# A change to a kernel

A Trainium2 kernel in Tile for eight cores. Each change is traced through the code before it is run; then its result is given, and at the end why.

## The inputs

From the reference program:

~~~python
D_MODEL = 2048
BATCH = 1
SEQ = 512
DEPTH = 1
MIX_WIDTH = D_MODEL
HG_DK = 128
HG_DV = 128
HG_HEADS = (MIX_WIDTH // 2) // HG_DV
HG_K = HG_HEADS * HG_DK
HG_V = HG_HEADS * HG_DV
GDN_DK = 128
GDN_DV = 128
GDN_HEADS = (MIX_WIDTH - HG_V) // GDN_DV
GDN_K = GDN_HEADS * GDN_DK
GDN_V = GDN_HEADS * GDN_DV
CONV_W = 4
CHUNK = 64
D_FF = 4 * D_MODEL
N_DIR = 2
EPS = 1e-6
IN_SPLITS = (HG_K, HG_K, HG_K, HG_V, HG_V,
             GDN_K, GDN_K, GDN_V, GDN_V,
             N_DIR * GDN_HEADS, N_DIR * GDN_HEADS)
IN_COLS = sum(IN_SPLITS)
kernel_name = "hymba_style_hgrn2_gated_deltanet_encoder_layer"
_first_inputs = setup_float32
_narrow_inputs = setup_float32
~~~

## The kernel

This version passes the check below. Parts that the changes do not touch are left out, as marked.

~~~python
from contextlib import ExitStack
import numpy as np
import ml_dtypes
import concourse.bass as bass
import concourse.tile as tile
from concourse import mybir
ALL8 = ("core_a", "core_b", "hbm")
GROUPS = [list(range(8))]
BF = mybir.dt.bfloat16
F32 = mybir.dt.float32
U8 = mybir.dt.uint8
ACT = mybir.ActivationFunctionType
ALU = mybir.AluOpType
P, T, D, KT = 128, 512, 2048, 16
EPS = 1e-6
S_HQ, S_HFF, S_HFB, S_HI, S_HG, S_GQ, S_GK, S_GV, S_GZ = range(9)
def input_shard_spec():
    return {
        "hg_lb_logits_fwd": (None, ALL8),
        "hg_lb_logits_bwd": (None, ALL8),
        "gdn_a_log": (None, None, ALL8),
        "gdn_dt_bias": (None, None, ALL8),
# ... lines 23 to 30 left out
def _const_bf():
    return np.eye(P).astype(ml_dtypes.bfloat16)
# ... lines 33 to 47 left out
def kernel(tc, ins, outs):
    nc = tc.nc
    out = outs[0]
    V, S, G, PE = nc.vector, nc.scalar, nc.gpsimd, nc.tensor
# ... lines 52 to 55 left out
    with ExitStack() as top:
        wp = top.enter_context(tc.sbuf_pool(name="wp", bufs=1))
        cp = top.enter_context(tc.sbuf_pool(name="cp", bufs=1))
# ... lines 59 to 64 left out
        NB = {"s": 3, "h": 2, "a": 1}
        def psg(name, shape=(P, 512), dt=F32, tag="s"):
            return pp.tile(list(shape), dt, name=name, tag=tag, bufs=NB[tag])
        def psm(name, shape=(P, 512), dt=F32):
            return pp.tile(list(shape), dt, name=name, tag="mm", bufs=2)
        x = ins["x"]
        rows = cq.tile([64, P], BF, name="rows")
        cbf = cp.tile([P, cbf_np.shape[1]], BF, name="cbf")
        G.dma_start(out=cbf[:], in_=cbf_d[:, :])
        S.dma_start(out=rows[0:8, :], in_=ins["norm1_w"][0, :].rearrange("(a b) -> a b", b=P))
        S.preload_act_table_set("natural_log_exp_and_others")
        xq = winp.tile([P, 2, 1024], BF, name="xq", tag="whg")
# ... lines 77 to 82 left out
        EV = KT * 256 + 32
        pair = {}
        def load_into(t_, si, cuts=(0, KT)):
            wst[si] = t_
            for k0, k1 in zip(cuts[-2::-1], cuts[:0:-1]):
                nc.sync.dma_start(out=t_[:, k0:k1, :], in_=w_in[0, k0 * P:k1 * P, bass.ds(pid * P + si * 1024, P)].rearrange("(k p) c -> p k c", p=P))
        def load_stream(si, cuts=(0, KT)):
            n_ = len(wst)
            if n_ % 2 == 0:
                pair[0] = winp.tile([P, EV], BF, name=f"wpair{n_ // 2}", tag=f"pair{n_ // 2}")
            load_into(pair[0][:, (n_ % 2) * 2048:(n_ % 2) * 2048 + 2048].rearrange("p (k c) -> p k c", c=P), si, cuts)
        load_stream(S_GK)
        wba = winp.tile([P, KT, 32], BF, name="wba", tag="wba")
        scal = cq.tile([P, 4], BF, name="scal")
        rows2 = cq.tile([32, P], BF, name="rows2")
# ... lines 98 to 102 left out
        cu = cq.tile([P, cu_np.shape[1]], U8, name="cu")
        G.dma_start(out=rows2[12:14, :], in_=ins["norm2_w"][0, :].rearrange("(a b) -> a b", b=P))
        G.dma_start(out=rows2[14:15, :], in_=ins["hg_norm_w"][:, :])
        G.dma_start(out=rows2[15:16, :], in_=ins["gdn_norm_w"][:, :])
        G.dma_start(out=rows2[16:18, :], in_=ins["hg_lb_logits_fwd"][:, :])
        G.dma_start(out=rows2[18:20, :], in_=ins["hg_lb_logits_bwd"][:, :])
        mk = cq.tile([P, 3, 2, P], BF, name="mk")
        tri, ntri, neg = [[mk[:, a, d, :] for d in range(2)] for a in range(3)]
        epsc = cp.tile([P, 2], F32, name="epsc")
        V.memset(epsc[:, 0:1], EPS)
        V.memset(epsc[:, 1:2], 128 * EPS)
        ones1 = cq.tile([P, P], BF, name="ones1")
        V.memset(ones1[:], 1.0)
        ones128 = cq.tile([P, P], BF, name="ones128")
        V.memset(ones128[:], 128.0)
        onesm = cp.tile([P, P], BF, name="onesm")
        V.memset(onesm[:], 1.0 / 128)
        zer = cq.tile([P, P], BF, name="zer")
        V.memset(zer[:], 0.0)
        rsF = cq.tile([P, T], BF, name="rsF")
        V.memset(rsF[:], 1.0)
        V.memset(rsF[:].rearrange("p (n c) -> p n c", c=128)[:, :, 0:1], 0.0)
        rsB = cq.tile([P, T], BF, name="rsB")
        V.memset(rsB[:], 1.0)
        V.memset(rsB[:].rearrange("p (n c) -> p n c", c=128)[:, :, 127:128], 0.0)
        def zero_bank(ap_):
            PE.matmul(ap_, zer[:], zer[:].unsqueeze(1).broadcast_to([P, 4, P]), start=True, stop=False, skip_group_check=True)
        hts = [winp.tile([P, 4, 2, 4, P], BF, name=f"ht{a}", tag=f"ht{a}") for a in range(2)]
        KA = [f * 8 + 2 * b + j for b in range(4) for j in range(2) for f in range(2)]
        KO = KA[::-1]
        def hk(kt):
            return hts[(kt % 8) // 4][:, :, kt // 8, kt % 4, :]
        xown8 = cp.tile([P, 8, 256], BF, name="xown8")
        cum = cq.tile([P, 14, 4, 64], U8, name="cum")
        ss1 = cp.tile([P, 4], F32, name="ss1")
        rstd1 = cp.tile([P, 1], F32, name="rstd1")
        junk = xp.tile([P, 1024], BF, name="junk")
        junk2 = xp.tile([P, 1024], BF, name="junk2")
        xs = xp.tile([P, 1024], BF, name="xs")
        vhg = winp.tile([P, 4, P], BF, name="vhg")
        bg = winp.tile([P, 4, 4], F32, name="bg")
        hs = [xp.tile([P, 2, P], BF, name=f"hs{b}") for b in range(4)]
        bgp = psg("bgp", (P, 4, 32), tag="h")
        def bg_mm(a):
            for tt in range(4):
                for kt in KA[4 * a:4 * a + 4]:
                    PE.matmul(bgp[:, tt, :], hk(kt)[:, tt, :], wba[:, kt, :], start=a + tt == 0 and kt == KA[0], stop=kt == KA[-1], skip_group_check=True)
        ET_ = mybir.EngineType
        with tc.collective(replica_groups=GROUPS, shared_outs=[hts[0][:], hts[1][:], xown8[:]], sems=5) as cc, \
# ... lines 152 to 161 left out
            n1T = cq.tile([P, 8], F32, name="n1T")
# ... lines 163 to 167 left out
            for a in range(2):
# ... lines 169 to 171 left out
                for b in (2 * a, 2 * a + 1):
                    V.tensor_tensor(out=hs[b][:], in0=pst[:, 2 * b - 4 * a:2 * b - 4 * a + 2], in1=n1T[:, 2 * b:2 * b + 2].unsqueeze(2).broadcast_to([P, 2, P]), op=ALU.mult)
                    dst = hts[a][:, :, :, 2 * b - 4 * a:2 * b - 4 * a + 2, :].rearrange("p t f j c -> p (t f) j c")
                    inc = cc.remote_dma_broadcast_einops(dst, hs[b][:], remote_sem=cc.sems[b], repeat="R p j c -> S p R j c")
                    cc.wait_inc(cc.sems[b], inc, acquire=[dst])
            V.memset(pair[0][:, 2048:2048 + 3 * 640].rearrange("p (a b) -> p a b", b=640)[:, :, 0:1], 0.0)
            load_stream(S_HFF, (0, 5, 10, KT))
# ... lines 179 to 189 left out
            with tc.issue_after(cum_i.ins):
                inc = cc.remote_dma_broadcast_einops(xown8[:], xq[:].rearrange("p f c -> p (f c)"), remote_sem=cc.sems[4], rearrange="R p (S c) -> S p R c")
                cc.wait_inc(cc.sems[4], inc, acquire=[xown8[:]])
            xown = xown8[:, 0::2, :]
            if True:
# ... lines 195 to 200 left out
                load_into(winp.tile([P, KT, P], BF, name="whg", tag="whg")[:], S_HG)
                wo = wp.tile([P, KT, 256], BF, name="wo")
                nc.sync.dma_start(out=wo[:], in_=ins["w_out"][0].rearrange("(k p) c -> p k c", p=P))
                w1 = wp.tile([P, KT, 1024], BF, name="w1", tag="w1")
                for h in range(4):
                    nc.sync.dma_start(out=w1[:, 4 * h:4 * h + 4, :], in_=ins["w_mlp_in"][0, 512 * h:512 * h + 512, :].rearrange("(k p) c -> p k c", p=P))
                fnw = cp.tile([P, 256], BF, name="fnw")
                nc.sync.dma_start(out=fnw[:], in_=ins["final_norm_w"][0:256].partition_broadcast(P))
        xst.close()
        sp = ph1.enter_context(tc.sbuf_pool(name="sp", bufs=1, reuse_waits="tile"))
        rp2 = psg("rp2", (P, 64), BF, "a")
        PE.transpose(rp2[:, 0:20], rows2[0:20, :], ident[0:20, 0:20])
        cols = cp.tile([P, 20], F32, name="cols")
# ... lines 214 to 216 left out
        CL = -40.0
        def tmp(name, tag, bufs):
            return sp.tile([P, T], F32, name=name, tag=tag, bufs=bufs)
        def proj(si, name, tag, bufs):
            ps = psm(name)
            ko = range(KT - 1, -1, -1)
            for kt in ko:
                PE.matmul(ps[:], wst[si][:, kt, :], hk(kt), start=kt == ko[0], stop=kt == ko[-1])
            u = tmp(name + "_u", tag, bufs)
            with tc.high_priority(2000):
                V.tensor_scalar(u[:], ps[:], CL, None, op0=ALU.max)
            return u
        dg = cq.tile([P, 12, P], BF, name="dg")
        for i in (4, 5, 6, 7, 0, 1, 2, 3, 8, 9, 10, 11):
            V.tensor_scalar(dg[:, i, :], ident, cols[:, i:i + 1], None, op0=ALU.mult)
        def stream(si, name):
            ps = psm(name)
            ko = KA if si == S_GK else KO
            for kt in ko:
                PE.matmul(ps[:], wst[si][:, kt, :], hk(kt), start=kt == ko[0], stop=kt == ko[-1])
            u = sp.tile([P, T + 3], BF, name=name + "_pad", tag="upad", bufs=2)
            G.memset(u[:, 0:2], 0.0)
            G.memset(u[:, T + 2:T + 3], 0.0)
            with tc.high_priority(2000):
                S.copy(u[:, 2:T + 2], ps[:])
            return u
        def conv(u, name, cidx):
            pc = psg(name + "_c", tag="h" if cidx == 0 else "a")
            for j in range(4):
                PE.matmul(pc[:], dg[:, cidx * 4 + j, :], u[:, j:j + T], start=j == 0, stop=j == 3)
            return pc
        def conv_stream(si, name, cidx, outdt, pc=None):
            if pc is None:
                pc = conv(stream(si, name), name, cidx)
            uc, e = (tcb[:, 2, :], tcb[:, 3, :]) if cidx == 0 else (tcb[:, 0, :], tcb[:, 1, :])
            o = uc if outdt == F32 else sp.tile([P, T], outdt, name=name + "_s")[:]
            with tc.high_priority(400):
                V.tensor_scalar(uc, pc[:], CL, None, op0=ALU.max)
                S.activation(e, uc, ACT.Exp, scale=-1.0)
                S.activation(e, e, ACT.Ln, bias=1.0)
                S.activation(e, e, ACT.Exp, scale=-1.0)
                V.tensor_tensor(out=o, in0=uc, in1=e, op=ALU.mult)
            return o, e
        def l2n(oe, name, ones, eps):
            o, rn = oe
            sq = sp.tile([P, T], BF, name=name + "_sq", tag="sq", bufs=2)
            S.activation(sq[:], o, ACT.Square)
            pn = psg(name + "_n", tag="h")
            PE.matmul(pn[:], ones[:], sq[:], start=True, stop=True)
            S.activation(rn, pn[:], ACT.Ln, bias=eps)
            S.activation(rn, rn, ACT.Exp, scale=-0.5)
            r = sp.tile([P, T], BF, name=name + "_nb")
            V.tensor_tensor(out=r[:], in0=o, in1=rn, op=ALU.mult)
            return r
        gk_u = sp.tile([P, T + 3], BF, name="gk_pad", tag="upad", bufs=2)
# ... lines 272 to 275 left out
        with tc.manual_schedule(engines={ET_.PE, ET_.Activation, ET_.DVE}):
            dl = sp.tile([P, 2], F32, name="dl")
            V.tensor_tensor(out=dl[:], in0=cols[:, 16:20:2], in1=cols[:, 17:20:2], op=ALU.subtract)
            V.tensor_scalar(dl[:], dl[:], CL, None, op0=ALU.max)
            lbt = sp.tile([P, 2], F32, name="lbt")
            S.activation(lbt[:], dl[:], ACT.Exp, scale=-1.0)
            S.activation(lbt[:], lbt[:], ACT.Ln, bias=1.0)
            nlk = sp.tile([P, 2], F32, name="nlk")
# ... lines 284 to 296 left out
        tcb = winp.tile([P, 4, T], F32, name="tcb", tag="tcb")
        gk_uc, gk_e = tcb[:, 0, :], tcb[:, 1, :]
        kn_sq = sp.tile([P, T], BF, name="kn_sq", tag="sq", bufs=2)
        kn = sp.tile([P, T], BF, name="kn_nb")
# ... lines 301 to 314 left out
        beta = sp.tile([P, 4, 2], F32, name="beta")
# ... lines 316 to 319 left out
        nbeta = sp.tile([P, 4, 2], F32, name="nbeta")
        V.tensor_scalar(nbeta[:], beta[:], -1.0, None, op0=ALU.mult)
        za = sp.tile([P, 4, 2], F32, name="za")
        V.tensor_tensor(out=za[:], in0=bg[:, :, 2:4], in1=scal[:, 2:4].unsqueeze(1).broadcast_to([P, 4, 2]), op=ALU.add)
        ab = sp.tile([P, 4, 2], F32, name="ab")
        V.scalar_tensor_tensor(out=ab[:], in0=za[:], scalar=-1.0, in1=za[:], op0=ALU.mult, op1=ALU.max)
        S.activation(ab[:], ab[:], ACT.Exp, scale=-1.0)
        S.activation(ab[:], ab[:], ACT.Ln, bias=1.0)
        sfp = sp.tile([P, 4, 2], F32, name="sfp")
        V.scalar_tensor_tensor(out=sfp[:], in0=za[:], scalar=0.0, in1=ab[:], op0=ALU.max, op1=ALU.add)
        ea = sp.tile([P, 2], F32, name="ea")
        S.activation(ea[:], scal[:, 0:2], ACT.Exp)
        g = sp.tile([P, 2, 4], F32, name="g")
        V.scalar_tensor_tensor(out=g[:].rearrange("p d c -> p c d"), in0=sfp[:], scalar=-1.0,
                               in1=ea[:].unsqueeze(1).broadcast_to([P, 4, 2]), op0=ALU.mult, op1=ALU.mult)
        g3 = sp.tile([P, 2, 8], BF, name="g3")
        gr = sp.tile([P, 2, 8], F32, name="gr")
        gv = g[:].rearrange("p d c -> p (d c)")
        V.tensor_copy(g3[:, 0, :], gv)
        V.tensor_tensor(out=gr[:, 0, :], in0=gv, in1=g3[:, 0, :], op=ALU.subtract)
        V.tensor_copy(g3[:, 1, :], gr[:, 0, :])
        pcg = psg("pcg", (P, 2, 3, 4))
        for d in range(2):
            for i_, lh in enumerate((tri[d], ntri[d], ones1[:])):
                for k_ in range(2):
                    PE.matmul(pcg[:, d, i_, :], lh, g3[:, k_, d * 4:d * 4 + 4], start=k_ == 0, stop=k_ == 1)
        ngc = sp.tile([P, 2, 4], F32, name="ngc")
        V.tensor_scalar(ngc[:], pcg[:, :, 0, :], -1.0, None, op0=ALU.mult)
        ec = sp.tile([P, 2, 3, 4], F32, name="ec")
        S.activation(ec[:], pcg[:], ACT.Exp)
        egB, ET = [], []
        for d in range(2):
            pb = psg(f"gcB{d}", (P, 4, P))
            for c in range(4):
                for k_ in range(2):
                    PE.matmul(pb[:, c, :], g3[:, k_, d * 4 + c:d * 4 + c + 1].broadcast_to([P, P]), tri[d], start=c + k_ == 0, stop=False, skip_group_check=True)
            e_ = sp.tile([P, T], BF, name=f"egB{d}")
            S.activation(e_[:], pb[:].rearrange("p c t -> p (c t)"), ACT.Exp)
            egB.append(e_)
            for c in range(4):
                PE.matmul(pb[:, c, :], ident, neg[d], start=False, stop=True, skip_group_check=True)
            et = sp.tile([P, 4, P], BF, name=f"ET{d}")
            for c in range(4):
                S.activation(et[:, c, :], pb[:, c, :], ACT.Exp, bias=ngc[:, d, c:c + 1])
            ET.append(et)
        xn2T = cp.tile([P, 2, 4, P], BF, name="xn2T")
        idf2 = cp.tile([P, P], F32, name="idf2")
        G.tensor_copy(idf2[:], ident)
        pG = psg("pG", (P, 4, P))
        for c in range(4):
            PE.matmul(pG[:, c, :], kn[:, c * P:(c + 1) * P], kn[:, c * P:(c + 1) * P], start=True, stop=True)
        nat = []
        for d in range(2):
            n_ = sp.tile([P, 4, P], BF, name=f"nat{d}")
            for c in range(4):
                V.scalar_tensor_tensor(out=n_[:, c, :], in0=pG[:, c, :], scalar=nbeta[:, c, d:d + 1], in1=ET[d][:, c, :], op0=ALU.mult, op1=ALU.mult)
            nat.append(n_)
        pk = psg("pk", (P, 4, P), BF, "a")
        for c in range(4):
            PE.transpose(pk[:, c, :], kn[:, c * P:(c + 1) * P], ident)
        kT = sp.tile([P, 4, P], BF, name="kT")
        S.copy(kT[:], pk[:])
        kd, kst = [], []
        for d in range(2):
            a_ = sp.tile([P, 4, P], BF, name=f"kd{d}")
            G.tensor_tensor(out=a_[:], in0=kT[:], in1=ec[:, d, 0, :].unsqueeze(2).broadcast_to([P, 4, P]), op=ALU.mult)
            b_ = sp.tile([P, 4, P], BF, name=f"kst{d}")
            G.tensor_tensor(out=b_[:], in0=kT[:], in1=ec[:, d, 1, :].unsqueeze(2).broadcast_to([P, 4, P]), op=ALU.mult)
            kd.append(a_)
            kst.append(b_)
        X, Z, Y = [], [], []
        with tc.issue_after(x_sent):
            for d in range(2):
                x_ = sp.tile([P, 4, P], BF, name=f"X{d}")
                z_ = sp.tile([P, 4, P], BF, name=f"Z{d}")
                y_ = sp.tile([P, 4, P], BF, name=f"Y{d}")
# ... lines 396 to 400 left out
                Y.append(y_)
        def colsel(t_, l, par):
            sz = 1 << l
            return t_[:].rearrange("p c (j b s) -> p (c j) b s", b=2, s=sz)[:, :, par, :]
        def lmask(l, kind):
            m = cu[:, (l * 2 + kind) * 64:(l * 2 + kind) * 64 + 64]
            return m
        def mview(ap_, l):
            return ap_.rearrange("p c (j s) -> p (c j) s", s=1 << l)
        def halfc(t_, l, par):
            return t_.rearrange("p (j b s) -> p j b s", b=2, s=1 << l)[:, :, par, :]
        for d in range(2):
# ... lines 413 to 442 left out
        qx, kx, alph, Sref, aT = [], [], [], [], []
# ... lines 444 to 469 left out
        for d in range(2):
            qk_ = sp.tile([P, 4, P], BF, name=f"qkT{d}")
            V.tensor_tensor(out=qk_[:], in0=pQ[:], in1=ET[d][:], op=ALU.mult)
            qkT.append(qk_)
            qe_ = sp.tile([P, T], BF, name=f"qe{d}")
# ... lines 475 to 480 left out
        vt = sp.tile([P, 4, P], BF, name="vt")
        S.copy(vt[:], pv[:])
        def x_own(h):
            pxo = psg(f"pxo{h}", (P, 2, 2, P), BF, "a")
            for j in range(2):
                for i_, tt in enumerate(HT[h]):
                    PE.transpose(pxo[:, j, i_, :], xown[:, tt, j * P:(j + 1) * P], ident)
            for j in range(2):
                S.activation(xn2T[:, j, HSEL[h], :], pxo[:, j], ACT.Copy, scale=n2T[:, j:j + 1])
        HSEL = [slice(1, 3), slice(0, 4, 3)]
        HT = [(1, 2), (0, 3)]
        x_own(0)
        uf.append(proj(S_HFB, "hf1", "th", 5))
        f_part(1)
        pw, nw = [], []
        for d in range(2):
            p_ = psg(f"pw{d}", (P, 4, P))
            for c in range(4):
                PE.matmul(p_[:, c, :], kd[d][:, c, :], Z[d][:, c, :], start=True, stop=True)
            n_ = sp.tile([P, 4, P], BF, name=f"nw{d}")
            S.mul(n_[:], p_[:], -1.0)
            nw.append(n_)
        uw = []
        for d in range(2):
            p_ = psg(f"uw{d}", (P, 4, P))
            uw.append(p_)
        vn = [sp.tile([P, 4, P], BF, name=f"vn{d}") for d in range(2)]
        for step in range(4):
            for d in range(2):
                c = step if d == 0 else 3 - step
                PE.matmul(uw[d][:, c, :], Z[d][:, c, :], vt[:, c, :], start=step == 0, stop=step == 0, skip_group_check=True)
        po = psg("po_gdn", (P, 4, P))
        first_o = [True] * 4
        cnt_o = [0] * 4
        Sb = [None, None]
        for step in range(4):
            for d in range(2):
                c = step if d == 0 else 3 - step
                if step > 0:
                    PE.matmul(uw[d][:, c, :], nw[d][:, c, :], Sb[d][:], start=False, stop=True, skip_group_check=True)
                S.activation(vn[d][:, c, :], uw[d][:, c, :], ACT.Copy, scale=beta[:, c, d:d + 1])
                nmm = 2 if step > 0 else 1
                def omm(lh, rh):
                    cnt_o[c] += 1
                    PE.matmul(po[:, c, :], lh, rh, start=step + d == 0, stop=cnt_o[c] == (4 if c in (1, 2) else 3), skip_group_check=True)
                if step > 0:
                    omm(Sb[d][:], qe[d][:, c * P:(c + 1) * P])
                if step < 3:
                    pkv = psg(f"pkv{step}{d}", (P, P), tag="a")
                    PE.matmul(pkv[:], kst[d][:, c, :], vn[d][:, c, :], start=True, stop=True)
                    sb_ = sp.tile([P, P], BF, name=f"S{step}{d}", tag=f"S{d}", bufs=2)
                    if step == 0:
                        V.tensor_copy(sb_[:], pkv[:])
                    else:
                        V.scalar_tensor_tensor(out=sb_[:], in0=Sb[d][:], scalar=ec[:, d, 2, c:c + 1], in1=pkv[:], op0=ALU.mult, op1=ALU.add)
                    Sb[d] = sb_
                omm(vn[d][:, c, :], qkT[d][:, c, :])
        hip = psg("hip", (P, 4, P), tag="h")
        for tt in range(4):
            for kt in KO:
                PE.matmul(hip[:, tt, :], hk(kt)[:, tt, :], wst[S_HI][:, kt, :], start=kt == KO[0], stop=kt == KO[-1])
        S.copy(vhg[:], hip[:])
        kxs, kos, fxs = [], [], []
        KB = [[(1, 0, 1), (2, 0, 2), (3, 0, 3)], [(2, 3, 4), (1, 2, 4), (0, 0, 4)]]
        for d in range(2):
            b_, m_ = hb_[d], hm_[d]
            b3 = b_[:].rearrange("p (n c) -> p n c", c=128)
            b4 = b_[:].rearrange("p (n c) -> p n c", c=32)
            ri = 15 if d == 0 else 16
            li = 127 if d == 0 else 0
            rr = b4[:, :, ri]
            r4 = b3[:, :, ri:128:32]
            df = hd_[d]
            df4 = df[:].rearrange("p (n c) -> p n c", c=32)
            V.tensor_tensor(out=df4, in0=b4, in1=b4[:, :, ri:ri + 1].broadcast_to([P, 16, 32]), op=ALU.subtract)
            fx = sp.tile([P, 68], F32, name=f"fx{d}")
            V.tensor_copy(fx[:, 0:16], rr)
            V.tensor_tensor(out=fx[:, 16:32].rearrange("p (n h) -> p n h", h=4), in0=b3[:, :, li:li + 1].broadcast_to([P, 4, 4]), in1=r4, op=ALU.subtract)
            V.tensor_copy(fx[:, 32:36], b3[:, :, li])
            offs, o_ = {}, 36
            for i, j0, j1 in KB[d]:
                offs[i] = fx[:, o_:o_ + 4 * (j1 - j0)].rearrange("p (n h) -> p n h", h=j1 - j0)
                o_ += 4 * (j1 - j0)
                V.tensor_tensor(out=offs[i], in0=r4[:, :, i:i + 1].broadcast_to([P, 4, j1 - j0]), in1=r4[:, :, j0:j1], op=ALU.subtract)
            S.activation(fx[:, 0:o_], fx[:, 0:o_], ACT.Exp)
            V.tensor_tensor(out=m_[:], in0=m_[:], in1=df[:], op=ALU.add)
            k_ = sp.tile([P, T], BF, name=f"kx{d}")
            S.activation(k_[:], m_[:], ACT.Exp, scale=-1.0, bias=nlk[:, d:d + 1])
            k4 = k_[:].rearrange("p (n c) -> p n c", c=32)
            ks_ = sp.tile([P, T], BF, name=f"ksx{d}", tag="ksx", bufs=1)
            G.tensor_tensor(out=ks_[:].rearrange("p (n c) -> p n c", c=32), in0=k4, in1=fx[:, 16:32].unsqueeze(2).broadcast_to([P, 16, 32]), op=ALU.mult)
            ko = {}
            for i, j0, j1 in KB[d]:
                ko[i] = sp.tile([P, 4, (j1 - j0) * 32], BF, name=f"ko{d}{i}")
                G.tensor_tensor(out=ko[i][:].rearrange("p n (h c) -> p n h c", c=32), in0=k_[:].rearrange("p (n h c) -> p n h c", h=4, c=32)[:, :, j0:j1, :],
                                in1=offs[i].unsqueeze(3).broadcast_to([P, 4, j1 - j0, 32]), op=ALU.mult)
            S.activation(df[:], df[:], ACT.Exp)
            kxs.append(k_)
            kos.append(ko)
            fxs.append(fx)
            pt = psg(f"pt{d}", (P, 4, P), BF, "h")
            for p4 in range(4):
                PE.transpose(pt[:, p4, :], ks_[:, p4 * P:(p4 + 1) * P], ident)
            kt_ = sp.tile([P, 4, P], BF, name=f"kxT{d}")
            S.copy(kt_[:], pt[:])
            kvp = psg(f"kv{d}", (P, 4, P), tag="h")
            rng = range(0, 3) if d == 0 else range(3, 0, -1)
            for n in rng:
                PE.matmul(kvp[:, n, :], kt_[:, n, :], vhg[:, n, :], start=True, stop=True)
            sr = sp.tile([P, 4, P], BF, name=f"Sref{d}")
            kv0, kv1, kv2 = [kvp[:, n, :] for n in rng]
            _, n1, n2 = rng
            st = 1 if d == 0 else -1
            S.copy(sr[:, n1, :], kv0)
            u_ = sp.tile([P, P], F32, name=f"U{d}")
            V.tensor_copy(u_[:], kv0)
            V.scalar_tensor_tensor(out=u_[:], in0=u_[:], scalar=fx[:, 32 + n1:33 + n1], in1=kv1, op0=ALU.mult, op1=ALU.add)
            G.tensor_copy(sr[:, n2, :], u_[:])
            V.scalar_tensor_tensor(out=sr[:, n2 + st, :], in0=u_[:], scalar=fx[:, 32 + n2:33 + n2], in1=kv2, op0=ALU.mult, op1=ALU.add)
            Sref.append(sr)
        def c4(t_):
            return t_.rearrange("p (c t) -> p c t", c=4)
        qst = {}
        def hg_q(h):
# ... lines 605 to 607 left out
            u = sp.tile([P, 2, P], F32, name=f"hq_u{h}", tag="tg", bufs=4)
            e = sp.tile([P, 2, P], F32, name=f"hq_e{h}", tag="tL", bufs=4)
            with tc.high_priority(400):
                V.tensor_scalar(u[:], ps[:], CL, None, op0=ALU.max)
                S.activation(e[:], u[:], ACT.Exp, scale=-1.0)
                S.activation(e[:], e[:], ACT.Ln, bias=1.0)
                S.activation(e[:], e[:], ACT.Exp, scale=-1.0)
                V.scalar_tensor_tensor(out=u[:], in0=u[:], scalar=scale_q, in1=e[:], op0=ALU.mult, op1=ALU.mult)
            qs_, qis = [], []
            for d in range(2):
                fx = fxs[d]
                q_ = sp.tile([P, 2, P], BF, name=f"qx{h}{d}")
                V.tensor_tensor(out=q_[:], in0=u[:], in1=c4(hd_[d][:])[:, HSEL[h], :], op=ALU.mult)
                qi = sp.tile([P, 2, P], BF, name=f"qi{h}{d}")
                (V if h else G).tensor_tensor(out=qi[:].rearrange("p n (i c) -> p n i c", c=32), in0=q_[:].rearrange("p n (i c) -> p n i c", c=32),
                                in1=c4(fx[:, 0:16])[:, HSEL[h], :].unsqueeze(3).broadcast_to([P, 2, 4, 32]), op=ALU.mult)
                qs_.append(q_)
                qis.append(qi)
            qst[h] = qs_, qis
        def hg_attn(h):
            pa = psg(f"pa{h}", (P, 2, 2, P), tag="h")
            zero_bank(pa[:].rearrange("p d c t -> p (d c) t"))
            for d in range(2):
                k_, ko, q_ = kxs[d], kos[d], qst[h][0][d]
                for c_, c in enumerate(HT[h]):
                    for i in range(4):
                        if d == 1 and i == 0:
                            continue
                        o_ = i * 32
                        PE.matmul(pa[o_:o_ + 32, d, c_, o_:o_ + 32], k_[:, c * P + o_:c * P + o_ + 32], q_[:, c_, o_:o_ + 32], start=False, stop=True,
                                  skip_group_check=True, tile_position=(0, o_))
                    for i, j0, j1 in KB[d]:
                        PE.matmul(pa[j0 * 32:j1 * 32, d, c_, i * 32:i * 32 + 32], ko[i][:, c, :], q_[:, c_, i * 32:i * 32 + 32], start=False, stop=True,
                                  skip_group_check=True, tile_position=(0, j0 * 32))
            a_ = sp.tile([P, 2, 2, P], BF, name=f"aT{h}")
            with tc.issue_after(x_sent):
                G.memset(a_[:], 0.0)
            V.copy_predicated(a_[:], cu[:, 896:1152].rearrange("p (d t) -> p d t", d=2).unsqueeze(2).broadcast_to([P, 2, 2, P]), pa[:])
            qst[h] += (a_,)
        def hg_out(h):
            _, qis, a_ = qst[h]
            poh = psg(f"po_hg{h}", (P, 2, P), tag="h")
            for c_, n in enumerate(HT[h]):
                PE.matmul(poh[:, c_, :], vhg[:, n, :], a_[:, 0, c_, :], start=c_ == 0, stop=False, skip_group_check=True)
                PE.matmul(poh[:, c_, :], vhg[:, n, :], a_[:, 1, c_, :], start=False, stop=False, skip_group_check=True)
                if n > 0:
                    PE.matmul(poh[:, c_, :], Sref[0][:, n, :], qis[0][:, c_, :], start=False, stop=n == 3, skip_group_check=True)
                if n < 3:
                    PE.matmul(poh[:, c_, :], Sref[1][:, n, :], qis[1][:, c_, :], start=False, stop=True, skip_group_check=True)
            return poh
        mixh = [cp.tile([P, 2, P], BF, name=f"mixh{h}") for h in range(2)]
        mixg = [cp.tile([P, 2, P], BF, name=f"mixg{h}") for h in range(2)]
        def gate_stream(si, name, nw_, h):
            ps = psm(f"{name}{h}", (P, 2, P))
            for kt in KO:
                PE.matmul(ps[:], wst[si][:, kt, :], hk(kt)[:, HSEL[h]], start=kt == KO[0], stop=kt == KO[-1])
            u = sp.tile([P, 2, P], F32, name=f"{name}_u{h}", tag="tg", bufs=4)
            L = sp.tile([P, 2, P], F32, name=f"{name}_L{h}", tag="tL", bufs=4)
            with tc.high_priority(1000):
                V.tensor_scalar(u[:], ps[:], CL, None, op0=ALU.max)
                S.activation(L[:], u[:], ACT.Exp, scale=-1.0)
                S.activation(L[:], L[:], ACT.Ln, bias=1.0)
                V.tensor_scalar(u[:], u[:], nw_, None, op0=ALU.mult)
            return u, L
        def norm(po_ap, name, ptag, uL, dst, h, mid=None):
            w, L = uL
            sq = sp.tile([P, 2, P], BF, name=f"{name}_osq{h}", tag="sq2", bufs=2)
# ... lines 675 to 680 left out
            rn = sp.tile([P, 2, P], F32, name=f"{name}_orn{h}", tag="tn", bufs=2)
# ... lines 682 to 685 left out
        ex = [winp.tile([P, EV], BF, name=f"ex1_{j}", tag=f"pair{j}") for j in range(2)]
        evg, evh = [[ex[j][:, h * 2048:(h + 1) * 2048].rearrange("p (r c t) -> p r c t", r=8, c=2) for h in range(2)] for j in range(2)]
        ox = [cp.tile([P, 2, 2, P], F32, name=f"ox{h}") for h in range(2)]
        x2s = [cp.tile([P, 2, 2, P], BF, name=f"x2s{h}") for h in range(2)]
        ev2 = [winp.tile([P, EV], BF, name="ev2_0", tag="pair2")[:, 0:4096], winp.tile([P, 4096], BF, name="ev2_1", tag="tcb")[:]]
# ... lines 691 to 699 left out
        def mlp_in(h, f):
            ps = psm(f"mi{h}{f}", (P, 2, P))
            for kt in range(KT):
                PE.matmul(ps[:], w1[:, kt, f * P:(f + 1) * P], ev2[h][:, kt // 2, kt % 2], start=kt == 0, stop=kt == KT - 1)
            mi[h, f] = ps
        hid = winp.tile([P, EV], BF, name="hid", tag="pair3")[:, 0:4096].rearrange("p (a b c) -> p a b c", a=2, b=8)
        def mlp_act(h, f):
            ps = mi[h, f]
            rl = cp.tile([P, 256], F32, name=f"rl{h}{f}", tag="rl", bufs=2)
            S.activation(rl[:], ps[:].rearrange("p c t -> p (c t)"), ACT.Relu)
            V.tensor_tensor(out=hid[:, h, f, :], in0=rl[:], in1=rl[:], op=ALU.mult)
        ACT_PE_DVE = {ET_.PE, ET_.DVE, ET_.Activation}
        ms = ExitStack()
        ms.enter_context(tc.manual_schedule(engines=ACT_PE_DVE))
        with tc.collective(replica_groups=GROUPS, shared_outs=[*evg, *evh, *ev2], sems=6) as cc:
            def send(sem, dst, src, pat):
                inc = cc.remote_dma_broadcast_einops(dst, src, remote_sem=cc.sems[sem], repeat=pat)
                cc.wait_inc(cc.sems[sem], inc, acquire=[dst])
            def send_mix(h):
                send(3 * h, evg[h], mixg[h][:], "R p c t -> S p R c t")
                send(3 * h + 1, evh[h], mixh[h][:], "R p c t -> S p R c t")
            def out_proj(h):
                op = psg(f"op{h}", (P, 2, 2, P))
                for part, src in enumerate((evg[h], evh[h])):
                    for j in range(2):
                        for r in range(8):
                            PE.matmul(op[:, j], wo[:, 8 * (1 - part) + r, j * P:(j + 1) * P], src[:, r, :, :],
                                      start=part + j + r == 0, stop=part == 1 and r == 7, skip_group_check=True)
                for j in range(2):
                    V.scalar_tensor_tensor(out=x2s[h][:, j, :, :], in0=op[:, j], scalar=n2T[:, j:j + 1], in1=xn2T[:, j, HSEL[h], :], op0=ALU.mult, op1=ALU.add)
                send(3 * h + 2, ev2[h], x2s[h][:], "R p j c t -> S p R j c t")
                S.copy(ox[h][:], op[:])
# ... lines 732 to 748 left out
            out_proj(1)
            x2_sent = cc.last_trigger.ins
        ph1.close()
        sp = top.enter_context(tc.sbuf_pool(name="s2", bufs=1, reuse_waits="tile"))
        w2 = [winp.tile([P, 16, 256], BF, name=f"w2_{h}", tag=f"ht{h}")[:] for h in range(2)] + [sp.tile([P, 16, 256], BF, name="w2_2")[:], winp.tile([P, EV], BF, name="w2_3", tag="pair0")[:, 0:4096].rearrange("p (a b) -> p a b", b=256)]
        def load_w2(h, eng):
            w2v = ins["w_mlp_out"][0].rearrange("(r f p) c -> p f r c", r=8, p=P)
            return [eng.dma_start(out=w2[h][:, 8 * j:8 * j + 8, :], in_=w2v[:, 2 * h + j, :, :]) for j in range(2)]
        x2 = sp.tile([P, 4, 256], F32, name="x2")
        ss2 = sp.tile([P, 4], F32, name="ss2")
        ssg = cp.tile([P, 8, 8], BF, name="ssg")
        with tc.issue_after(x2_sent):
            for h in range(4):
                load_w2(h, G)
        sst = sp.tile([P, 4], F32, name="sst")
        r2 = sp.tile([P, 4], F32, name="r2")
        hidg = [sp.tile([P, 8, 2, 256], BF, name=f"hidg{q_}")[:] for q_ in range(7)]
        hidg.append(winp.tile([P, EV], BF, name="hidg7", tag="pair1")[:, 0:4096].rearrange("p (a b c) -> p a b c", a=8, b=2))
        with tc.collective(replica_groups=GROUPS, shared_outs=hidg, sems=8) as cc:
            def residual(h):
                for i_, tt in enumerate(HT[h]):
                    px = psg(f"x2T{tt}", (P, 2, P), tag="h")
                    for j in range(2):
                        PE.transpose(px[:, j, :], ox[h][:, j, i_, :], idf2[:])
                    V.tensor_tensor(out=x2[:, tt, :], in0=px[:].rearrange("p j c -> p (j c)"), in1=xown[:, tt, :], op=ALU.add)
                    jk2 = sp.tile([P, 256], F32, name=f"jk2{tt}", tag="jk2", bufs=2)
                    S.activation(jk2[:], x2[:, tt, :], ACT.Square, accum_out=ss2[:, tt:tt + 1])
            for h in range(2):
                for f in range(8):
# ... lines 778 to 780 left out
                    if f % 2:
                        q_ = h * 4 + f // 2
                        inc = cc.remote_dma_broadcast_einops(hidg[q_], hid[:, h, f - 1:f + 1, :], remote_sem=cc.sems[q_], repeat="R p f t -> S p R f t")
                        cc.wait_inc(cc.sems[q_], inc, acquire=[hidg[q_]])
                residual(h)
        ms.close()
        fint_ = wp.tile([P, KT * 1024], BF, name="fint", tag="w1")
        fint = fint_[:, 0:3 * 8 * 258].rearrange("p (n r c) -> p n r c", n=3, r=8)
        fin3 = [fint_[:, 8192 + 1040 * g_:8192 + 1040 * g_ + 1040].rearrange("p (r c) -> p r c", r=8) for g_ in range(2)]
        with tc.collective(replica_groups=GROUPS, shared_outs=[fint, *fin3, ssg[:]], sems=6) as cc, \
                tc.manual_schedule(engines={ET_.PE, ET_.DVE, ET_.Activation}):
            sss = cp.tile([P, 8], BF, name="sss")
            V.tensor_copy(sss[:, 0:4], ss2[:])
            V.tensor_tensor(out=sss[:, 4:8], in0=ss2[:], in1=sss[:, 0:4], op=ALU.subtract)
            inc = cc.remote_dma_broadcast_einops(ssg[:], sss[:], remote_sem=cc.sems[4], repeat="R p a -> S p R a")
            cc.wait_inc(cc.sems[4], inc, acquire=[ssg[:]])
            V.reduce_sum(sst[:], ssg[:].rearrange("p r (h t) -> p t r h", h=2), axis=mybir.AxisListType.XY)
            V.tensor_scalar(r2[:], sst[:], 1.0 / D, EPS, op0=ALU.mult, op1=ALU.add)
            V.reciprocal(r2[:], r2[:])
            def mlp_out(n_, tt):
                h, i_ = n_ // 2, n_ % 2
                nh = 2 if n_ == 3 else 1
                w_ = 256 // nh
                fs = sp.tile([P, 2, 130], BF, name=f"fs{tt}", tag="fs", bufs=4) if nh == 2 else sp.tile([P, 258], BF, name=f"fs{tt}", tag="fs", bufs=4)
                for g_ in range(nh):
                    c0 = g_ * w_
                    ps = psg(f"mo{tt}{g_}", (P, w_))
                    for q_ in range(4):
                        for fj in range(2):
                            for r in range(8):
                                PE.matmul(ps[:], hidg[h * 4 + q_][:, r, fj, i_ * P:(i_ + 1) * P], w2[q_][:, fj * 8 + r, c0:c0 + w_],
                                          start=q_ + fj + r == 0, stop=q_ == 3 and fj == 1 and r == 7)
                    y = sp.tile([P, w_], F32, name=f"y{tt}{g_}", tag="y", bufs=2)
                    V.scalar_tensor_tensor(out=y[:], in0=ps[:], scalar=r2[:, tt:tt + 1], in1=x2[:, tt, c0:c0 + w_], op0=ALU.mult, op1=ALU.add)
                    f_ = fs[:, g_, :] if nh == 2 else fs[:]
                    jk = sp.tile([P, 256], F32, name=f"jk{tt}{g_}", tag="jk2", bufs=2)
                    sf = sp.tile([P, 2], F32, name=f"sf{tt}{g_}", tag="sf", bufs=2)
                    S.activation(jk[:, 0:w_], y[:], ACT.Square, accum_out=sf[:, 0:1])
                    V.tensor_tensor(out=f_[:, 0:w_], in0=y[:], in1=fnw[:, c0:c0 + w_], op=ALU.mult)
                    V.tensor_copy(f_[:, w_:w_ + 1], sf[:, 0:1])
                    V.tensor_tensor(out=f_[:, w_ + 1:w_ + 2], in0=sf[:, 0:1], in1=f_[:, w_:w_ + 1], op=ALU.subtract)
                    k_ = n_ if nh == 1 else (3, 5)[g_]
                    dst = fint[:, n_] if nh == 1 else fin3[g_]
                    inc = cc.remote_dma_broadcast_einops(dst, f_, remote_sem=cc.sems[k_], repeat="R p c -> S p R c")
                    cc.wait_inc(cc.sems[k_], inc, acquire=[dst])
                    if n_ == 3 and g_ == 0:
                        final(2, order[2])
            def final3(tt):
                rf2 = sp.tile([P, 3], F32, name="rf3")
                rf = rf2[:, 2:3]
                V.reduce_sum(rf2[:, 0:1], fin3[0][:, :, 128:130], axis=mybir.AxisListType.XY)
                V.tensor_scalar(rf2[:, 0:1], rf2[:, 0:1], 1.0 / D, EPS, op0=ALU.mult, op1=ALU.add)
                V.reduce_sum(rf2[:, 1:2], fin3[1][:, :, 128:130], axis=mybir.AxisListType.XY)
                S.activation(rf, rf2[:, 1:2], ACT.Ln, scale=1.0 / D, bias=rf2[:, 0:1])
                S.activation(rf, rf, ACT.Exp, scale=-0.5)
                o_ = sp.tile([P, 8, 2, P], BF, name=f"o{tt}", tag="o", bufs=2)
                def cols_of(r0, r1):
                    return [(o_[:, r0:r1, g_, :], fin3[g_][:, r0:r1, 0:128]) for g_ in range(2)]
                def store(r0, r1):
                    nc.sync.dma_start(out=out[0, tt * P:(tt + 1) * P, 256 * r0:256 * r1], in_=o_[:, r0:r1].rearrange("p r g c -> p (r g c)"))
                for o__, f__ in cols_of(0, 4):
                    V.tensor_scalar(o__, f__, rf, None, op0=ALU.mult)
                store(0, 4)
                for o__, f__ in cols_of(6, 8):
                    S.activation(o__, f__, ACT.Copy, scale=rf)
                for o__, f__ in cols_of(4, 6):
                    V.tensor_scalar(o__, f__, rf, None, op0=ALU.mult)
                store(4, 8)
            def final(n_, tt):
                rf = sp.tile([P, 1], F32, name=f"rf{tt}", tag="rf", bufs=2)
                V.reduce_sum(rf[:], fint[:, n_, :, 256:258], axis=mybir.AxisListType.XY)
                S.activation(rf[:], rf[:], ACT.Ln, scale=1.0 / D, bias=epsc[:, 0:1])
                S.activation(rf[:], rf[:], ACT.Exp, scale=-0.5)
                o_ = sp.tile([P, 8, 256], BF, name=f"o{tt}", tag="o", bufs=2)
                V.tensor_scalar(o_[:, 0:4, :], fint[:, n_, 0:4, 0:256], rf[:, 0:1], None, op0=ALU.mult)
                S.activation(o_[:, 4:8, :], fint[:, n_, 4:8, 0:256], ACT.Copy, scale=rf[:, 0:1])
                nc.sync.dma_start(out=out[0, tt * P:(tt + 1) * P, 0:1024], in_=o_[:, 0:4, :].rearrange("p r c -> p (r c)"))
                nc.sync.dma_start(out=out[0, tt * P:(tt + 1) * P, 1024:2048], in_=o_[:, 4:8, :].rearrange("p r c -> p (r c)"))
            order = (1, 2, 0, 3)
            for n_ in range(4):
                mlp_out(n_, order[n_])
                if 0 < n_ < 3:
                    final(n_ - 1, order[n_ - 1])
            final3(order[3])
~~~

## The check

Each version is built for the chip and then run in the instruction-level simulator with its race detector on. The run must end, and the outputs must be finite and agree with the reference within bounds. A version can fail by a data race, a semaphore race, a deadlock, NaN or inf, wrong values, a read of memory that it has not written, or a refusal by the build. The simulator fills memory that was never written with NaN and refuses most reads of bytes that still belong to an earlier tile. Tile gives a tile its slot at its first write; tiles of one tag take their slots in the order in which the code first writes them, while other ready work may be reordered; a deadlock over slots is found when the kernel is built.

## Change 1, to the kernel above

~~~diff
--- before.py
+++ after.py
@@ -353,7 +353,7 @@
             for c in range(4):
                 for k_ in range(2):
                     PE.matmul(pb[:, c, :], g3[:, k_, d * 4 + c:d * 4 + c + 1].broadcast_to([P, P]), tri[d], start=c + k_ == 0, stop=False, skip_group_check=True)
-            e_ = sp.tile([P, T], BF, name=f"egB{d}")
+            e_ = sp.tile([P, T], BF, name=f"egB{d}", tag=f"egB{d}")
             S.activation(e_[:], pb[:].rearrange("p c t -> p (c t)"), ACT.Exp)
             egB.append(e_)
             for c in range(4):
@@ -370,7 +370,7 @@
             PE.matmul(pG[:, c, :], kn[:, c * P:(c + 1) * P], kn[:, c * P:(c + 1) * P], start=True, stop=True)
         nat = []
         for d in range(2):
-            n_ = sp.tile([P, 4, P], BF, name=f"nat{d}")
+            n_ = sp.tile([P, 4, P], BF, name=f"nat{d}", tag=f"nat{d}")
             for c in range(4):
                 V.scalar_tensor_tensor(out=n_[:, c, :], in0=pG[:, c, :], scalar=nbeta[:, c, d:d + 1], in1=ET[d][:, c, :], op0=ALU.mult, op1=ALU.mult)
             nat.append(n_)
@@ -497,7 +497,7 @@
             p_ = psg(f"pw{d}", (P, 4, P))
             for c in range(4):
                 PE.matmul(p_[:, c, :], kd[d][:, c, :], Z[d][:, c, :], start=True, stop=True)
-            n_ = sp.tile([P, 4, P], BF, name=f"nw{d}")
+            n_ = sp.tile([P, 4, P], BF, name=f"nw{d}", tag=f"nat{d}")
             S.mul(n_[:], p_[:], -1.0)
             nw.append(n_)
         uw = []
@@ -540,8 +540,15 @@
             for kt in KO:
                 PE.matmul(hip[:, tt, :], hk(kt)[:, tt, :], wst[S_HI][:, kt, :], start=kt == KO[0], stop=kt == KO[-1])
         S.copy(vhg[:], hip[:])
-        kxs, kos, fxs = [], [], []
-        KB = [[(1, 0, 1), (2, 0, 2), (3, 0, 3)], [(2, 3, 4), (1, 2, 4), (0, 0, 4)]]
+        fxs = []
+        KB = [[(1, 0, 1), (2, 0, 2), (3, 0, 3)], [(2, 3, 4), (1, 2, 4), (0, 1, 4)]]
+        KO_ = [sp.tile([P, 2176], BF, name=f"KO{d}") for d in range(2)]
+        KX = [t_[:, 0:2048].rearrange("p (i n k) -> p i n k", i=4, n=4) for t_ in KO_]
+        KD = [t_[:].rearrange("p (i x) -> p i x", x=544)[:, :, 0:512].rearrange("p i (n k) -> p i n k", k=P)[:, :, :, 0:32] for t_ in KO_]
+        with tc.issue_after(x_sent):
+            for i in range(3):
+                G.memset(KX[0][:, i, :, (i + 1) * 32:], 0.0)
+                G.memset(KX[1][:, i + 1, :, :(i + 1) * 32], 0.0)
         for d in range(2):
             b_, m_ = hb_[d], hm_[d]
             b3 = b_[:].rearrange("p (n c) -> p n c", c=128)
@@ -564,24 +571,18 @@
                 V.tensor_tensor(out=offs[i], in0=r4[:, :, i:i + 1].broadcast_to([P, 4, j1 - j0]), in1=r4[:, :, j0:j1], op=ALU.subtract)
             S.activation(fx[:, 0:o_], fx[:, 0:o_], ACT.Exp)
             V.tensor_tensor(out=m_[:], in0=m_[:], in1=df[:], op=ALU.add)
-            k_ = sp.tile([P, T], BF, name=f"kx{d}")
-            S.activation(k_[:], m_[:], ACT.Exp, scale=-1.0, bias=nlk[:, d:d + 1])
-            k4 = k_[:].rearrange("p (n c) -> p n c", c=32)
+            S.activation(KD[d], m_[:].rearrange("p (n i c) -> p i n c", i=4, c=32), ACT.Exp, scale=-1.0, bias=nlk[:, d:d + 1])
             ks_ = sp.tile([P, T], BF, name=f"ksx{d}", tag="ksx", bufs=1)
-            G.tensor_tensor(out=ks_[:].rearrange("p (n c) -> p n c", c=32), in0=k4, in1=fx[:, 16:32].unsqueeze(2).broadcast_to([P, 16, 32]), op=ALU.mult)
-            ko = {}
+            G.tensor_tensor(out=ks_[:].rearrange("p (n i c) -> p i n c", i=4, c=32), in0=KD[d], in1=fx[:, 16:32].rearrange("p (n i) -> p i n", i=4).unsqueeze(3).broadcast_to([P, 4, 4, 32]), op=ALU.mult)
             for i, j0, j1 in KB[d]:
-                ko[i] = sp.tile([P, 4, (j1 - j0) * 32], BF, name=f"ko{d}{i}")
-                G.tensor_tensor(out=ko[i][:].rearrange("p n (h c) -> p n h c", c=32), in0=k_[:].rearrange("p (n h c) -> p n h c", h=4, c=32)[:, :, j0:j1, :],
+                G.tensor_tensor(out=KX[d][:, i, :, j0 * 32:j1 * 32].rearrange("p n (h c) -> p n h c", c=32), in0=KD[d][:, j0:j1].rearrange("p h n c -> p n h c"),
                                 in1=offs[i].unsqueeze(3).broadcast_to([P, 4, j1 - j0, 32]), op=ALU.mult)
             S.activation(df[:], df[:], ACT.Exp)
-            kxs.append(k_)
-            kos.append(ko)
             fxs.append(fx)
             pt = psg(f"pt{d}", (P, 4, P), BF, "h")
             for p4 in range(4):
                 PE.transpose(pt[:, p4, :], ks_[:, p4 * P:(p4 + 1) * P], ident)
-            kt_ = sp.tile([P, 4, P], BF, name=f"kxT{d}")
+            kt_ = sp.tile([P, 4, P], BF, name=f"kxT{d}", tag=f"egB{d}")
             S.copy(kt_[:], pt[:])
             kvp = psg(f"kv{d}", (P, 4, P), tag="h")
             rng = range(0, 3) if d == 0 else range(3, 0, -1)
@@ -626,19 +627,10 @@
             qst[h] = qs_, qis
         def hg_attn(h):
             pa = psg(f"pa{h}", (P, 2, 2, P), tag="h")
-            zero_bank(pa[:].rearrange("p d c t -> p (d c) t"))
             for d in range(2):
-                k_, ko, q_ = kxs[d], kos[d], qst[h][0][d]
                 for c_, c in enumerate(HT[h]):
                     for i in range(4):
-                        if d == 1 and i == 0:
-                            continue
-                        o_ = i * 32
-                        PE.matmul(pa[o_:o_ + 32, d, c_, o_:o_ + 32], k_[:, c * P + o_:c * P + o_ + 32], q_[:, c_, o_:o_ + 32], start=False, stop=True,
-                                  skip_group_check=True, tile_position=(0, o_))
-                    for i, j0, j1 in KB[d]:
-                        PE.matmul(pa[j0 * 32:j1 * 32, d, c_, i * 32:i * 32 + 32], ko[i][:, c, :], q_[:, c_, i * 32:i * 32 + 32], start=False, stop=True,
-                                  skip_group_check=True, tile_position=(0, j0 * 32))
+                        PE.matmul(pa[:, d, c_, i * 32:i * 32 + 32], KX[d][:, i, c, :], qst[h][0][d][:, c_, i * 32:i * 32 + 32], start=True, stop=True)
             a_ = sp.tile([P, 2, 2, P], BF, name=f"aT{h}")
             with tc.issue_after(x_sent):
                 G.memset(a_[:], 0.0)
@@ -756,7 +748,7 @@
             return [eng.dma_start(out=w2[h][:, 8 * j:8 * j + 8, :], in_=w2v[:, 2 * h + j, :, :]) for j in range(2)]
         x2 = sp.tile([P, 4, 256], F32, name="x2")
         ss2 = sp.tile([P, 4], F32, name="ss2")
-        ssg = cp.tile([P, 8, 8], BF, name="ssg")
+        ssg = cp.tile([P, 8, 4], F32, name="ssg")
         with tc.issue_after(x2_sent):
             for h in range(4):
                 load_w2(h, G)
@@ -784,24 +776,21 @@
                         cc.wait_inc(cc.sems[q_], inc, acquire=[hidg[q_]])
                 residual(h)
         ms.close()
-        fint_ = wp.tile([P, KT * 1024], BF, name="fint", tag="w1")
-        fint = fint_[:, 0:3 * 8 * 258].rearrange("p (n r c) -> p n r c", n=3, r=8)
-        fin3 = [fint_[:, 8192 + 1040 * g_:8192 + 1040 * g_ + 1040].rearrange("p (r c) -> p r c", r=8) for g_ in range(2)]
+        fint_ = wp.tile([P, KT * 512], F32, name="fint", tag="w1")
+        fint = fint_[:, 0:3 * 8 * 129].rearrange("p (n r c) -> p n r c", n=3, r=8)
+        fin3 = [fint_[:, 4096 + 520 * g_:4096 + 520 * g_ + 520].rearrange("p (r c) -> p r c", r=8) for g_ in range(2)]
         with tc.collective(replica_groups=GROUPS, shared_outs=[fint, *fin3, ssg[:]], sems=6) as cc, \
                 tc.manual_schedule(engines={ET_.PE, ET_.DVE, ET_.Activation}):
-            sss = cp.tile([P, 8], BF, name="sss")
-            V.tensor_copy(sss[:, 0:4], ss2[:])
-            V.tensor_tensor(out=sss[:, 4:8], in0=ss2[:], in1=sss[:, 0:4], op=ALU.subtract)
-            inc = cc.remote_dma_broadcast_einops(ssg[:], sss[:], remote_sem=cc.sems[4], repeat="R p a -> S p R a")
+            inc = cc.remote_dma_broadcast_einops(ssg[:], ss2[:], remote_sem=cc.sems[4], repeat="R p a -> S p R a")
             cc.wait_inc(cc.sems[4], inc, acquire=[ssg[:]])
-            V.reduce_sum(sst[:], ssg[:].rearrange("p r (h t) -> p t r h", h=2), axis=mybir.AxisListType.XY)
+            V.reduce_sum(sst[:], ssg[:].rearrange("p r t -> p t r"), axis=mybir.AxisListType.X)
             V.tensor_scalar(r2[:], sst[:], 1.0 / D, EPS, op0=ALU.mult, op1=ALU.add)
             V.reciprocal(r2[:], r2[:])
             def mlp_out(n_, tt):
                 h, i_ = n_ // 2, n_ % 2
                 nh = 2 if n_ == 3 else 1
                 w_ = 256 // nh
-                fs = sp.tile([P, 2, 130], BF, name=f"fs{tt}", tag="fs", bufs=4) if nh == 2 else sp.tile([P, 258], BF, name=f"fs{tt}", tag="fs", bufs=4)
+                fs = sp.tile([P, 2, 65], F32, name=f"fs{tt}", tag="fs", bufs=4) if nh == 2 else sp.tile([P, 129], F32, name=f"fs{tt}", tag="fs", bufs=4)
                 for g_ in range(nh):
                     c0 = g_ * w_
                     ps = psg(f"mo{tt}{g_}", (P, w_))
@@ -814,11 +803,8 @@
                     V.scalar_tensor_tensor(out=y[:], in0=ps[:], scalar=r2[:, tt:tt + 1], in1=x2[:, tt, c0:c0 + w_], op0=ALU.mult, op1=ALU.add)
                     f_ = fs[:, g_, :] if nh == 2 else fs[:]
                     jk = sp.tile([P, 256], F32, name=f"jk{tt}{g_}", tag="jk2", bufs=2)
-                    sf = sp.tile([P, 2], F32, name=f"sf{tt}{g_}", tag="sf", bufs=2)
-                    S.activation(jk[:, 0:w_], y[:], ACT.Square, accum_out=sf[:, 0:1])
-                    V.tensor_tensor(out=f_[:, 0:w_], in0=y[:], in1=fnw[:, c0:c0 + w_], op=ALU.mult)
-                    V.tensor_copy(f_[:, w_:w_ + 1], sf[:, 0:1])
-                    V.tensor_tensor(out=f_[:, w_ + 1:w_ + 2], in0=sf[:, 0:1], in1=f_[:, w_:w_ + 1], op=ALU.subtract)
+                    S.activation(jk[:, 0:w_], y[:], ACT.Square, accum_out=f_[:, w_ // 2:w_ // 2 + 1])
+                    V.tensor_tensor(out=f_[:, 0:w_ // 2].bitcast(BF), in0=y[:], in1=fnw[:, c0:c0 + w_], op=ALU.mult)
                     k_ = n_ if nh == 1 else (3, 5)[g_]
                     dst = fint[:, n_] if nh == 1 else fin3[g_]
                     inc = cc.remote_dma_broadcast_einops(dst, f_, remote_sem=cc.sems[k_], repeat="R p c -> S p R c")
@@ -828,14 +814,14 @@
             def final3(tt):
                 rf2 = sp.tile([P, 3], F32, name="rf3")
                 rf = rf2[:, 2:3]
-                V.reduce_sum(rf2[:, 0:1], fin3[0][:, :, 128:130], axis=mybir.AxisListType.XY)
+                V.reduce_sum(rf2[:, 0:1], fin3[0][:, :, 64:65], axis=mybir.AxisListType.XY)
                 V.tensor_scalar(rf2[:, 0:1], rf2[:, 0:1], 1.0 / D, EPS, op0=ALU.mult, op1=ALU.add)
-                V.reduce_sum(rf2[:, 1:2], fin3[1][:, :, 128:130], axis=mybir.AxisListType.XY)
+                V.reduce_sum(rf2[:, 1:2], fin3[1][:, :, 64:65], axis=mybir.AxisListType.XY)
                 S.activation(rf, rf2[:, 1:2], ACT.Ln, scale=1.0 / D, bias=rf2[:, 0:1])
                 S.activation(rf, rf, ACT.Exp, scale=-0.5)
                 o_ = sp.tile([P, 8, 2, P], BF, name=f"o{tt}", tag="o", bufs=2)
                 def cols_of(r0, r1):
-                    return [(o_[:, r0:r1, g_, :], fin3[g_][:, r0:r1, 0:128]) for g_ in range(2)]
+                    return [(o_[:, r0:r1, g_, :], fin3[g_][:, r0:r1, 0:64].bitcast(BF)) for g_ in range(2)]
                 def store(r0, r1):
                     nc.sync.dma_start(out=out[0, tt * P:(tt + 1) * P, 256 * r0:256 * r1], in_=o_[:, r0:r1].rearrange("p r g c -> p (r g c)"))
                 for o__, f__ in cols_of(0, 4):
@@ -848,12 +834,12 @@
                 store(4, 8)
             def final(n_, tt):
                 rf = sp.tile([P, 1], F32, name=f"rf{tt}", tag="rf", bufs=2)
-                V.reduce_sum(rf[:], fint[:, n_, :, 256:258], axis=mybir.AxisListType.XY)
+                V.reduce_sum(rf[:], fint[:, n_, :, 128:129], axis=mybir.AxisListType.XY)
                 S.activation(rf[:], rf[:], ACT.Ln, scale=1.0 / D, bias=epsc[:, 0:1])
                 S.activation(rf[:], rf[:], ACT.Exp, scale=-0.5)
                 o_ = sp.tile([P, 8, 256], BF, name=f"o{tt}", tag="o", bufs=2)
-                V.tensor_scalar(o_[:, 0:4, :], fint[:, n_, 0:4, 0:256], rf[:, 0:1], None, op0=ALU.mult)
-                S.activation(o_[:, 4:8, :], fint[:, n_, 4:8, 0:256], ACT.Copy, scale=rf[:, 0:1])
+                V.tensor_scalar(o_[:, 0:4, :], fint[:, n_, 0:4, 0:128].bitcast(BF), rf[:, 0:1], None, op0=ALU.mult)
+                S.activation(o_[:, 4:8, :], fint[:, n_, 4:8, 0:128].bitcast(BF), ACT.Copy, scale=rf[:, 0:1])
                 nc.sync.dma_start(out=out[0, tt * P:(tt + 1) * P, 0:1024], in_=o_[:, 0:4, :].rearrange("p r c -> p (r c)"))
                 nc.sync.dma_start(out=out[0, tt * P:(tt + 1) * P, 1024:2048], in_=o_[:, 4:8, :].rearrange("p r c -> p (r c)"))
             order = (1, 2, 0, 3)
~~~

### Trace

1. The diff in order.
 - `egB{d}` gets an explicit tag, and `kxT{d}` later takes the same tag.
 - `nat{d}` gets an explicit tag, and `nw{d}` later takes the same tag.
 - `kx{d}` and `ko{d}{i}` go. `KO_[d]`, [P, 2176] bf16, replaces them with two views, `KX` and `KD`; six GpSimd memsets are added; `KB[1]` changes (0,0,4) to (0,1,4).
 - The Exp, `ks_` and the offset products now use those views.
 - `hg_attn` drops `zero_bank` and its tiled matmuls for 16 full matmuls into `pa`.
 - `ssg` becomes F32 [P,8,4]; `sss` goes and `ss2` is sent directly.
 - `fint_`, `fint`, `fin3` and `fs` become F32 with bf16 data bitcast in; `sf` goes; the readers of the sums change columns.

2. Slot of `egB{d}`. Could `kxT{d}` overwrite `egB{d}` while it is wanted? Both are 1024 bytes per partition. The gate exponential's evident consumer is `qe{d}`, created before the `S.copy(kt_[:], pt[:])` that first writes `kxT`. Its computation lies in lines 475 to 480, which are left out. First-write order per tag is `egB0`, `kxT0` and `egB1`, `kxT1`, matching the code. Tile orders the second tile after all accessors of the first, and no printed access to `egB` comes after `kxT`.

3. Slot of `nat{d}`. Each of `nat` and `nw` is [P,4,P] bf16, 1024 bytes. `nw` is written from `pw`, a product with `Z[d]`, so the solve has ended for that direction. The `nat` readers sit in the omitted solve lines (413 to 442), before `nw` in code order; no printed line after `S.mul(n_[:], p_[:], -1.0)` names `nat`. On the printed lines there is no cycle: `nw` waits for earlier reads, and none of those needs `nw`.

4. View arithmetic. `KX[d]` puts (i,n,k) at 512i + 128n + k. `KD[d]` puts (i,n,c) at 544i + 128n + c, which is 512i + 128n + (32i + c). So `KD` is exactly the diagonal k block of query block i. First: i=0, n=0 gives columns 0 to 31. Middle: i=2, n=1 gives 1088+128 = 1216, equal to KX(2,1,64). Last: i=3, n=3, c=31 gives 1632+384+31 = 2047. The cut `0:512` at i=3 ends at 2144, inside 2176. The access stays in the tile, and its partition comes from dim 0.

5. Is every byte of `KX` that a matmul reads written first? For d=0, `KB[0]` fills j 0 for i=1, j 0-1 for i=2, j 0-2 for i=3. Memsets zero k from 32 (i=0), 64 (i=1), 96 (i=2). With the diagonal, each i has all 128 columns. For d=1, the products fill j 3 for i=2, j 2-3 for i=1, j 1-3 for i=0. Memsets `KX[1][:, i + 1, :, :(i + 1) * 32]` zero 0-31 for block 1, 0-63 for block 2, 0-95 for block 3. Block 0 now has its own diagonal through `KD`, which is why (0,0,4) became (0,1,4). Coverage is complete, each column written once.

6. Do the products alias? The read `KD[d][:, j0:j1]` takes diagonals of blocks j0..j1-1; the write goes to block i with i outside that range: i=2 reads j=3, i=0 reads 1 to 3. Reads and writes are disjoint, and Tile tracks the tile's accesses. Shapes: input [P,4,j1-j0,32] after `p h n c -> p n h c`, output and `offs` broadcast the same. `fx` for d=1 ends at 36 + 4·6 = 60, within 68.

7. `ks_` order. Output `p (n i c) -> p i n c` is at 128n + 32i + c. The factor `fx[:, 16:32]` was stored n-major, h inner, and is permuted to (i, n). The previous factor index was 4n+i, so the pairing is unchanged. All these GpSimd operands are SBUF; nothing there is in PSUM.

8. The memsets under `issue_after(x_sent)`. The edge is to an earlier send that `X`, `Z` and `Y` already use. It can only delay the memsets; nothing printed makes `x_sent` wait for `KO_`. The matmuls wait for the memsets through the tile dependency.

9. PSUM in `hg_attn`. `pa` is [P,2,2,P] F32, 2048 bytes, one bank. Each matmul writes 128 partitions by 32 columns; 2·2·4·32 = 512 columns, all written. Does a later start wipe earlier columns? The Trainium skill's PSUM page says that `first_mm` clears written-bits over the bank but not the data, and nothing here accumulates over a second matmul. So `zero_bank` is not needed. Former products per output block are kept: d=0, i=2 has rows 0-63 from `ko`, 64-95 from the diagonal, and zeros below. `copy_predicated` uses the same mask. Zero times a non-finite q could give NaN, but a non-finite q would already have met nonzero keys in the old diagonal product.

10. Space. Removed: `kx` 2·1024, `ko` (768+896)·2 = 3328, and the separate slots of `kxT` and `nw` 4096, total 9472. Added: 2·4352 = 8704. The pool shrinks by 768 bytes, so space is no concern there.

11. Tail buffers. `fint_` is 8192·4 = 32768 bytes, as the `w1` tag's 16·1024·2. `fint` ends at column 3096; `fin3` covers 4096 to 4615 and 4616 to 5135. A row is 129·4 = 516 bytes, as 258·2; a half is 65·4 = 260, as 130·2. Source and destination rows agree for every send, with no cast.

12. Is each sent `f_` fully written? With w_=256: columns 0-127 by `f_[:, 0:w_ // 2].bitcast(BF)`, 256 bf16, and column 128 by `accum_out`. With w_=128: columns 0-63 and 64. Both producers precede the send, and no column is left. The bitcast views have unit last step; row pitch 129 F32 is 258 bf16, even the odd F32 start of half 1 (65) is bf16 130.

13. Readers. `final` sums column 128 over r, `final3` column 64 of each half; the former hi and lo columns become one F32 value. `cols_of` and `final` bitcast the same 128 or 64 columns. The XY reduction over [P,8,1] is still the sum over r. Semaphores 0, 1, 2, 3, 5 and 4 keep one send each.

14. `ssg`. `ss2` columns 0 to 3 are all written by `residual(0)` (1, 2) and `residual(1)` (0, 3) before the send. `ssg` [P,8,4] with `p r t -> p t r` and axis X gives [P,4], matching `sst`. `ss2` is not written later. F32 exchange loses nothing.

15. Weighing. No printed line yields a certain fault. The remaining uncertainty is in omitted readers of `nat` and `egB`, and in the builder's bitcast of strided views. The riskiest new access is the full 128-column read of `KX[d][:, i, c, :]`; the memsets with `KD` and `KB` cover every column. The forecast is a pass.

Verdict before the run: it passes the check (chance of passing: 86 in 100).

### Result

The version passed the check.

## Why change 1 passed

A near version produced NaN or inf:

~~~text
concourse.bass_interp.WorkerFailure: Worker process crashed during simulation: 1 (exit code 1), 2 (exit code 1), 3 (exit code 1), 4 (exit code 1), 6 (exit code 1), 8 (exit code 1)
Worker 1 raised bass_rust.NonfiniteError: fs1_1879 has 1 nan elements, 0.0030281007751937986%
(The other workers' errors are in this exception's `raised`, and on stderr.)
~~~

From that version to this one (the hunks that bear on the fault; 2 others are left out):

~~~diff
--- before.py
+++ after.py
@@ -777,7 +777,7 @@
                 residual(h)
         ms.close()
-        fint_ = wp.tile([P, KT * 1024], BF, name="fint", tag="w1")
-        fint = fint_[:, 0:3 * 8 * 258].rearrange("p (n r c) -> p n r c", n=3, r=8)
-        fin3 = [fint_[:, 8192 + 1040 * g_:8192 + 1040 * g_ + 1040].rearrange("p (r c) -> p r c", r=8) for g_ in range(2)]
+        fint_ = wp.tile([P, KT * 512], F32, name="fint", tag="w1")
+        fint = fint_[:, 0:3 * 8 * 129].rearrange("p (n r c) -> p n r c", n=3, r=8)
+        fin3 = [fint_[:, 4096 + 520 * g_:4096 + 520 * g_ + 520].rearrange("p (r c) -> p r c", r=8) for g_ in range(2)]
         with tc.collective(replica_groups=GROUPS, shared_outs=[fint, *fin3, ssg[:]], sems=6) as cc, \
                 tc.manual_schedule(engines={ET_.PE, ET_.DVE, ET_.Activation}):
@@ -791,5 +791,5 @@
                 nh = 2 if n_ == 3 else 1
                 w_ = 256 // nh
-                fs = sp.tile([P, 2, 130], BF, name=f"fs{tt}", tag="fs", bufs=4) if nh == 2 else sp.tile([P, 258], BF, name=f"fs{tt}", tag="fs", bufs=4)
+                fs = sp.tile([P, 2, 65], F32, name=f"fs{tt}", tag="fs", bufs=4) if nh == 2 else sp.tile([P, 129], F32, name=f"fs{tt}", tag="fs", bufs=4)
                 for g_ in range(nh):
                     c0 = g_ * w_
@@ -804,6 +804,6 @@
                     f_ = fs[:, g_, :] if nh == 2 else fs[:]
                     jk = sp.tile([P, 256], F32, name=f"jk{tt}{g_}", tag="jk2", bufs=2)
-                    S.activation(jk[:, 0:w_], y[:], ACT.Square, accum_out=f_[:, w_:w_ + 2].bitcast(F32))
-                    V.tensor_tensor(out=f_[:, 0:w_], in0=y[:], in1=fnw[:, c0:c0 + w_], op=ALU.mult)
+                    S.activation(jk[:, 0:w_], y[:], ACT.Square, accum_out=f_[:, w_ // 2:w_ // 2 + 1])
+                    V.tensor_tensor(out=f_[:, 0:w_ // 2].bitcast(BF), in0=y[:], in1=fnw[:, c0:c0 + w_], op=ALU.mult)
                     k_ = n_ if nh == 1 else (3, 5)[g_]
                     dst = fint[:, n_] if nh == 1 else fin3[g_]
~~~

The easiest place to break is the packed row that carries bf16 data and an F32 sum of squares. Now `fs` and `fint_` are F32. The sum is a native F32 column, `accum_out=f_[:, w_ // 2:w_ // 2 + 1]`, and only the payload is reinterpreted, by `f_[:, 0:w_ // 2].bitcast(BF)`.

The near version kept `fs` as BF and wrote the sum through `f_[:, w_:w_ + 2].bitcast(F32)`. Two bf16 halves of an F32 pattern then lay in a tile declared bf16. The low half is arbitrary mantissa bits; when bits 7 to 14 of it are all ones and the seven below are not all zero, it reads as a bf16 NaN. The message names `fs1_1879`, with 1 NaN element at 0.0030281%, which is 1 of 33024 = 128·258: one element of the whole bf16 `fs1` tile. That fits the non-finite check, which goes by the dtype of the view that is read, likely at the send, which reads `f_` as bf16 with no bitcast, though the message names no instruction.

Now the send reads the F32 tile through the F32 view `f_`, so the same check sees the sum whole. Payload pairs read as F32 are non-finite only if the odd bf16 element has an all-ones exponent, that is, is itself inf or NaN. In the keys, `KX` is fully covered by `KD`, the `KB` products and the memsets.

On a chip. No chip run of this version is shown, and a pass in the simulator leaves that open.

The trace in hindsight. The forecast was right. Steps 11 to 13 decide the tail: row sizes, full writing of `f_`, matching columns. They do not ask how bits look under the dtype of the view through which the send reads them, which is what separates the near version; step 15 ranked `KX` as riskiest and left the bitcast as a doubt. The run settles that doubt. Step 5 recounts correctly: d=1 block 0 has its diagonal plus j 1 to 3. Step 10's totals hold: 9472 removed, 8704 added. Steps 2 and 3 rested on left-out lines for the readers of `egB` and `nat`; the run settles their slots in the simulator.

Step 12's "even the odd F32 start of half 1 (65) is bf16 130" is true, 260 bytes in.

To carry over. When one tile carries two dtypes through bitcast, check how every bit pattern reads under the dtype of each view that reads it, which is the tile's declared dtype only where the read takes no bitcast: F32 bits read through a bf16 view can read as NaN, while finite bf16 pairs read through an F32 view stay finite.
